# A change to a kernel

A Trainium2 kernel in raw Bass. Each change is traced through the code before it is run; then its result is given, and at the end why.

## The inputs

From the reference program:

~~~python
D_MODEL = 1024
BATCH = 1
SEQ = 256
DEPTH = 2
N_BRANCH = 4
MIX_W = D_MODEL // N_BRANCH
HEAD_DIM = 64
CONV_A_K = 31
NA_HEADS = MIX_W // HEAD_DIM
NA_ROWS = 8
NA_COLS = 16
GRID_W = 64
DIL_HEADS = MIX_W // HEAD_DIM
DIL_PAIRS = ((128, 1), (512, 4), (2048, 16))
SWA_Q_HEADS = MIX_W // HEAD_DIM
SWA_KV_HEADS = SWA_Q_HEADS // 2
SWA_WINDOW = 128
Q_BLOCK = 128
ROPE_THETA = 500000.0
ROPE_DIMS = HEAD_DIM // 4
D_FF = 2816
FFN_CONV_K = 3
EPS = 1e-6
NEG_INF = -1e30
IN_SIZES = (
    N_BRANCH * D_MODEL,
    2 * MIX_W,
    3 * NA_HEADS * HEAD_DIM,
    3 * DIL_HEADS * HEAD_DIM,
    SWA_Q_HEADS * HEAD_DIM,
    2 * SWA_KV_HEADS * HEAD_DIM,
)
N_IN = sum(IN_SIZES)
IN_SPLITS = [int(s) for s in np.cumsum(IN_SIZES)[:-1]]
CTX_LEN = 256
N_MOD = 9
D_MIX = 1024
F_GROUPS = 4
F_GROUP_DIM = 64
F_W = F_GROUPS * F_GROUP_DIM
CONV_HEADS = 4
CONV_HEAD_DIM = 64
CONV_W = CONV_HEADS * CONV_HEAD_DIM
CONV_K = 3
MLA_HEADS = 8
QK_NOPE = 64
QK_ROPE = 32
V_DIM = 64
OFF_F = 0
def setup_inputs(seed=0):
    out = dict(first_inputs(seed))
    for name, value in second_inputs(seed + 1).items():
        if name != "x":
            out[name + "_2"] = value
    return out
def setup_inputs(seed=0):
    import zlib
    import numpy as np
    out = dict(_drawn_inputs(seed))
    spreads = {}
    factors = {'g_mix': 3.826,
     'gate_b': 8.0,
     'a_conv_b': 5.487,
     'a_ln_g': 4.441,
     'a_ln_b': 8.0,
     'na_qn': 8.0,
     'na_kn': 8.0,
     'na_rpb': 3.624,
     'dil_qn': 8.0,
     'dil_kn': 8.0,
     'swa_qn': 8.0,
     'swa_kn': 8.0,
     'swa_sink': 8.0,
     'g_ffn': 2.687,
     'ffn_conv_b': 5.36,
     'ctx_2': 5.291,
     'ffn1_norm_2': 8.0,
     'mix_norm_2': 7.998,
     'q_norm_2': 64.0,
     'w_uq_2': 2.941,
     'kv_norm_2': 64.0,
     'ffn2_norm_2': 64.0,
     'final_norm_2': 8.162}
    for name, (base, spread) in spreads.items():
        noise = np.random.default_rng([zlib.crc32(name.encode()), seed]).standard_normal(out[name].shape)
        drawn = base * np.exp(spread * noise) if base else spread * noise
        out[name] = __import__('jax').numpy.asarray(drawn.astype(out[name].dtype))
    for name, factor in factors.items():
        out[name] = (out[name] * factor).astype(out[name].dtype)
    return out
~~~

## The kernel

This version passes the check below. Parts that the changes do not touch are left out, as marked.

~~~python
from contextlib import ExitStack
import numpy as np
import concourse.bass as bass
from concourse import mybir
ALU = mybir.AluOpType
ACT = mybir.ActivationFunctionType
F32 = mybir.dt.float32
F32R = mybir.dt.float32r
AX_X = mybir.AxisListType.X
P = 128
DEPTH = 2
D = 1024
# ... lines 13 to 15 left out
DH = 64
# ... lines 17 to 56 left out
def table_arrays():
# ... lines 58 to 60 left out
    t["heads"] = np.kron(np.eye(2), np.ones((DH, DH)))
# ... lines 62 to 64 left out
    cos, sin, rot = np.ones((DH, SEQ)), np.zeros((DH, SEQ)), np.zeros((DH, DH))
# ... lines 66 to 118 left out
def plan_stream(A):
# ... lines 120 to 129 left out
    for l in range(DEPTH):
# ... lines 131 to 135 left out
        ph.append(Phase(f"1.{l}.swq", 1, (DC, 256), 2,
                        [(lambda d, e=e: d[:, :, e * DH:(e + 1) * DH], cols(w, OFF_SWQ + h * DH, 0, DH))
# ... lines 138 to 140 left out
        def branch_half(e, wb=A["w_branch"][l]):
            def rows(j):
                j = BRANCH_ORDER[j]
                if j == BRANCHES - 1:
                    return wb[j][e * P:(e + 1) * P, :].rearrange("(c p) d -> p c d", p=DH)
                return wb[j].rearrange("(c p) d -> p c d", p=P)[e * DH:(e + 1) * DH]
            return (lambda d, e=e: d[e * DH:(e + 1) * DH]), rows
# ... lines 148 to 194 left out
        p.after = q
    ph[-1].after = None
    return ph, mod, order
def mod_sites():
# ... lines 199 to 205 left out
    for l in range(DEPTH):
# ... lines 207 to 210 left out
        sites += [(("pair", l, k), n) for k, n in enumerate(PAIR_MODS[l])]
# ... lines 212 to 221 left out
MADE = {lu: k for k, lu in enumerate(lu for key, us in SITES.items() if key[0] == "down" or key[1] in MADE_GAPS for lu in us)}
# ... lines 223 to 263 left out
def build(nc, A, out, tables, where):
# ... lines 265 to 286 left out
    for k in ("na_qn", "na_kn", "dil_qn", "dil_kn", "swa_qn", "swa_kn"):
        for l in range(DEPTH):
            column[(k, l)] = sum(r.shape[0] for r in rows) + l
        rows.append(A[k].rearrange("l (a d) -> l a d", a=1).broadcast_to([DEPTH, 2, DH]))
# ... lines 291 to 312 left out
    with ExitStack() as ctx:
# ... lines 314 to 433 left out
        op_ = psum("op", [P, 512])
# ... lines 435 to 483 left out
        s_ohi = sem("s_ohi")
        s_olo = sem("s_olo")
# ... lines 486 to 542 left out
        def f32(ap):
            return ap.bitcast(F32)
        def resid(c, seg):
            return (x, xc)[seg][:, c, :]
        def norm_x(nseg, gain, hi, lo, bias=None, gain_of=None):
            def g(c, seg):
                return gain_of(c, seg) if gain_of else pcol(gain, c)
            return dict(chunks=[[(resid(c, s), s * SEQ, SEQ) for s in range(nseg)] for c in range(DC)],
                        width=nseg * SEQ, mat=ones, scale=1.0 / D,
                        jobs=[(resid(c, s), s * SEQ, SEQ, g(c, s), bias(c, s) if bias else None,
                               hi[:, c, s * SEQ:(s + 1) * SEQ], lo[:, c, s * SEQ:(s + 1) * SEQ])
                             for c in range(DC) for s in range(nseg)])
        def norm_rows(src, n, width, gain, hi, lo, c0):
            return dict(chunks=[[(src[:, c, 0:width], 0, width)] for c in range(n)],
                        width=width, mat=ones, scale=1.0 / (n * P),
                        jobs=[(src[:, c, 0:width], 0, width, pcol(gain, c), None,
                               hi[:, c0 + c, 0:width], lo[:, c0 + c, 0:width]) for c in range(n)])
# ... lines 560 to 562 left out
        def norm_heads(l, p):
            pair = head_tiles(p)
            w = 256 * (2 if p < 5 else 1)
            return dict(chunks=[[(pair, 0, w)]], width=w, mat=heads, scale=1.0 / DH,
                        jobs=[(pair, 0, w, pcol((qk_gain[p], l)), None, pair, None)])
# ... lines 568 to 572 left out
        def pairs_block1(l):
            out_ = []
            for br in range(3):
                for i in range(2):
                    r = [slice(DH * e, DH * e + DH) for e in range(2)]
                    tq, tk = (4 * br + i, 4 * br + 2 + i) if br < 2 else (8 + i, 10)
                    vc = [256 * br + DH * (2 * i + e) if br < 2 else 512 + DH * e for e in range(2)]
                    ch = 2 * (br + 1) + i
                    same = tab(t1, BLOCK1, ("na_bias", "dil_bias", "swa_bias")[br])
                    out_.append(dict(
                        scores=[[(qk[r[e], tq, P * t:P * t + P], qk[r[e], tk, :]) for t in range(2)] for e in range(2)],
                        v=[[v1[:, kt, vc[e]:vc[e] + DH] for kt in range(2)] for e in range(2)],
# ... lines 585 to 587 left out
                        sink=[sink[:, l, h:h + 1] for h in (i, i + 2)] if br == 2 else None,
                        hi=br_hi[:, ch, :], lo=br_lo[:, ch, :]))
            return out_
        def pairs_block2(last):
            out_ = []
            h2_hi, h2_lo = h2[last]
            def score(h, q0, k0, n):
                r, rr = slice(DH * (h % 2), DH * (h % 2) + DH), slice(ROPE * (h % 4), ROPE * (h % 4) + ROPE)
                return [(qn[r, h // 2, q0:q0 + P], kn[r, h // 2, k0:k0 + n]),
                        (qrope[rr, h // 4, q0:q0 + P], krope[rr, k0:k0 + n])]
            for seg in range(1 if last else 2):
                for i in range(MLA_H // 2):
                    for tiles in (((0,), (1,)) if seg == 0 else ((0, 1),)):
                        q0 = seg * SEQ + P * tiles[0]
                        w = P * len(tiles)
                        out_.append(dict(
                            tiles=len(tiles),
                            scores=[[score(2 * i + e, seg * SEQ + P * t, seg * SEQ, 512 // len(tiles)) for t in tiles]
                                    for e in range(2)],
                            v=[[v2[:, 2 * seg + kt, VD * (2 * i + e):VD * (2 * i + e) + VD] for kt in range(512 // w)]
                               for e in range(2)],
                            w=w, hi=h2_hi[:, 4 + i, q0:q0 + w], lo=h2_lo[:, 4 + i, q0:q0 + w]))
# ... lines 610 to 615 stand in the diff
        def rope_done(l, p):
            return 4 * l + p - 1
        def rope2_done(l, k):
            return 4 * DEPTH + 2 * l + k + 1
        def c2_done(l):
            return sum(len(c2_parts(m)) for m in range(l + 1))
        def c2_parts(l):
            if l == DEPTH - 1:
                return [lambda v: v[:, 0:2, 0:SEQ]]
            return [lambda v, ch=ch: v[:, ch, :] for ch in range(2)]
        def final_bank(t, half):
            return ((ptp, rotp), sp_)[t][half]
        def norm_mod(l, i, nseg):
            h2_hi, h2_lo = h2[l == DEPTH - 1 and i > 0]
            spec = norm_x(nseg, None, h2_hi, h2_lo,
                          bias=lambda c, s: mods[:, l, 3 * i * DC + c, s:s + 1],
                          gain_of=lambda c, s: mod_gs[:, l, i, c, s:s + 1])
            if nseg == 2 and (l, i) != (0, 0):
                spec["two"] = [dict(chunks=[[(resid(c, s), s * SEQ, SEQ)] for c in range(DC)], off=s * SEQ, width=SEQ,
                                    bank=(stat, op_)[s], scale=spec["scale"], jobs=spec["jobs"][s::2]) for s in range(2)]
            return spec
        sg_conv = u1[:, :, 0:SEQ]
# ... lines 638 to 650 left out
        def mod_batches():
            given, free = {}, 0
            for key, us in SITES.items():
                bank = op_ if key[0] == "mid" else stat
# ... lines 655 to 786 left out
        def _(pe):
            n = Count()
            def turn(blocks):
# ... lines 790 to 792 left out
                for b, src in enumerate(blocks):
                    r = src.shape[0]
                    ins = pe.transpose((ptp, op_)[k % 2][:, b * P:b * P + r], src, ident[0:r, 0:r])
# ... lines 796 to 834 left out
            def parted(t, bank, other, weights, hi, lo, nk, spec):
                for seg in range(2):
                    cols = slice(seg * SEQ, (seg + 1) * SEQ)
                    for k in range(nk):
# ... lines 839 to 841 left out
                        to = (bank, other)[seg][:, cols]
                        pe.matmul(to, wh, hi[:, k, cols], start=(k == 0), stop=False)
                        pe.matmul(to, wh, lo[:, k, cols], start=False, stop=False)
                        ins = pe.matmul(to, wl, hi[:, k, cols], start=False, stop=(k == nk - 1))
                    ins.then_inc((s_accx, s_acc)[seg], 1)
            def unit(name, j, i, hi, lo, width, weights, c0=0, ring=2, upto=None, free=None):
# ... lines 848 to 850 left out
                for m in range(upto or ph.tiles):
# ... lines 852 to 868 left out
                    for k in range(ph.shape[0]):
                        wh, wl = weights(whi, s % 2, m, k), weights(wlo, s % 2, m, k)
                        pe.matmul(bank, wh, hi[:, c0 + k, 0:width], start=(k == 0), stop=False)
                        pe.matmul(bank, wh, lo[:, c0 + k, 0:width], start=False, stop=False)
                        ins = pe.matmul(bank, wl, hi[:, c0 + k, 0:width], start=False, stop=(k == ph.shape[0] - 1))
                    ins.then_inc(s_acc, 1)
            def first_units(name, hi, lo, width, fresh, ctx_behind=False):
# ... lines 876 to 878 left out
                for step in range(DC + lag):
                    if step < DC:
                        pe.wait_ge(s_hl, n("hl", fresh))
                    for e, k in ((0, step), (1, step - lag)):
# ... lines 883 to 890 left out
                        for m in range(2):
# ... lines 892 to 895 left out
                            pe.matmul(bank, wh, lo[:, k, 0:width], start=False, stop=False)
# ... lines 897 to 899 left out
                if ctx_behind:
                    for e in range(2):
                        for k in range(DC):
                            if e == 0:
                                pe.wait_ge(s_hl, n("hl", 1))
                            for m in range(2):
# ... lines 906 to 909 left out
                                pe.matmul(bank, wh, lo[:, k, SEQ:2 * SEQ], start=False, stop=False)
# ... lines 911 to 913 left out
            def down(name, hi, lo, width, c0, alo0, spec=None):
                ph = by_name[name]
                for j in range(DC):
# ... lines 917 to 919 left out
                    if spec and j == DC - 1:
                        pe.wait_ge(s_accfree, t - 2)
                        parted(t, down_bank(ph, j), ctx_bank(ph), lambda w, k: w[:, s % 2, k * P:(k + 1) * P], hi, lo, FH, spec)
                        continue
                    bank = down_bank(ph, j)[:, 0:width]
                    for k in range(FH):
# ... lines 926 to 929 left out
                        pe.matmul(bank, wh, lo[:, c0 + k, 0:width], start=False, stop=False)
# ... lines 931 to 935 left out
            def values(t, hi, lo, c0, nk, tok, wcols, slot, width):
# ... lines 937 to 940 left out
                for k in range(nk):
                    pe.matmul(bank, hi[:, c0 + k, cols], wcols(whi, slot, k), start=(k == 0), stop=False)
                    pe.matmul(bank, lo[:, c0 + k, cols], wcols(whi, slot, k), start=False, stop=False)
# ... lines 944 to 965 left out
            def head_weigh(a, job):
                b = n("job") + a
                pe.wait_ge(s_pts, b + 1)
                if b:
                    pe.wait_ge(s_olo, b)
                for kt in range(2):
                    for e in range(2):
                        ins = pe.matmul(op_[e * DH:(e + 1) * DH, 0:SEQ], job["v"][e][kt],
                                        prt1[:, e, kt * SEQ:(kt + 1) * SEQ], start=(kt == 0), stop=(kt == 1))
# ... lines 975 to 983 left out
            def rotate(l, p):
                pe.wait_ge(s_plain, 8 * l + p + 1)
                bank, w = rotp if p == 2 else op_, 512 if p < 5 else 256
                if p == 3:
                    pe.wait_ge(s_turned, n("turn"))
                if p == 4:
                    pe.wait_ge(s_olo, n("job") + 1)
# ... lines 991 to 994 left out
            def pair_scores(a, job):
                b = n("job") + a
                if b >= 2:
                    pe.wait_ge(s_exp, b - 1)
                w = 512 // job["tiles"]
                for t in range(job["tiles"]):
                    for term in range(2):
                        for e in range(2):
                            q_, k_ = job["scores"][e][t][term]
                            ins = pe.matmul(score_banks(b)[:, e * 512 + t * w:e * 512 + (t + 1) * w], q_, k_,
                                            start=(term == 0), stop=(term == 1))
                ins.then_inc(s_sc, 1)
            def pair_turn(a, job, last_):
                b = n("job") + a
                pe.wait_ge(s_prob, b + 1)
                if a < last_ - 1:
                    pe.wait_ge(s_pts, b)
                elif a == last_:
                    pe.wait_ge(s_pts, b - 1)
                to = turn_banks(b, a, last_ + 1)
                for e in range(2):
                    for c in range(4):
                        dst = e * 512 + ((c % 2) * 2 + c // 2 if job["tiles"] == 2 else c) * P
                        ins = pe.transpose(to[:, dst:dst + P], pr2[:, b % 2, e, c * P:(c + 1) * P], ident)
                ins.then_inc(s_pt, 1)
# ... lines 1020 to 1030 stand in the diff
                k = n("mod", 1) - 1
                g = mod_phases[l].g[u]
                pe.wait_ge(s_raw[g % RAW], mod_phases[l].landed[u])
                bank, e, free = mod_place[l, u]
                if e == 0 and free:
                    pe.wait_ge(s_modout, free)
                to = bank[:, 64 * e:64 * e + 64].rearrange("p (m i) -> p m i", m=2)
                for c in range(DC):
                    w = raw[:, g % RAW, c * 256:(c + 1) * 256].rearrange("p (m q i) -> p m q i", m=2, q=4)
                    for q in range(4):
                        ins = pe.matmul(to[32 * q:32 * q + 32, :, :], cond[:, c, :], w[:, :, q, :],
                                        start=(c == 0), stop=(c == DC - 1))
                ins.then_inc(s_modmm, 1)
            def made_unit(l, u):
                n("mod", 1)
                pe.wait_ge(s_msum, MADE[l, u] + 1)
                bank, e, free = mod_place[l, u]
                if e == 0 and free:
                    pe.wait_ge(s_modout, free)
                to = bank[:, 64 * e:64 * e + 64].rearrange("p (m i) -> p m i", m=2)
                for s in range(2):
                    w = sum_at(e)[:, s, :].rearrange("p (m q i) -> p m q i", m=2, q=4)
                    for q in range(4):
                        ins = pe.matmul(to[32 * q:32 * q + 32, :, :], pick[:, s, :], w[:, :, q, :],
# ... lines 1055 to 1075 left out
            for l in range(DEPTH):
# ... lines 1077 to 1175 left out
                for j in range(BRANCHES):
# ... lines 1177 to 1179 left out
                    else:
                        pe.wait_ge(s_olo, n("job") - len(pairs) + 2 * br)
# ... lines 1182 to 1216 left out
            for l in range(DEPTH):
# ... lines 1218 to 1298 left out
                        pe.matmul(acc[t % 2][:, 0:512], wh, h2_lo[:, 2 + k, :], start=False, stop=False)
                        ins = pe.matmul(acc[t % 2][:, 0:512], wl, h2_hi[:, 2 + k, :], start=False, stop=(k == 1))
                    ins.then_inc(s_acc, 1)
                for tok in range(4):
                    values(ph.t0 + 4 + tok, h2_hi, h2_lo, 2, 2, tok,
                           lambda w, s_, k: w[:, s_, k * D + 512:(k + 1) * D], s, 512)
                pe.wait_ge(s_accfree, by_name[nm + "ukv"].t0)
                pe.wait_ge(s_roped, rope2_done(l, 0))
                for m in range(2):
                    ins = pe.matmul(rotp[:, m * SEQ:(m + 1) * SEQ], tab(t2, BLOCK2, "rot2"), qrope[:, m, 0:SEQ],
                                    start=True, stop=True)
                ins.then_inc(s_rot, 1)
                n("rot", 1)
                for lu in SITES["mid", l, 1 if last else 2]:
                    mod_unit(*lu)
                pairs = pairs_block2(last)
                pe.wait_ge(s_roped, rope2_done(l, 1))
                pe.wait_ge(s_f1e, 2 * n("four"))
                pe.wait_ge(s_f2lo, n("four"))
                pe.wait_ge(s_flat, n("norm"))
                pe.wait_ge(s_accfree, by_name[nm + "ukv"].t0 + 8)
                pair_scores(0, pairs[0])
                end = len(pairs) - 1
                for k in range(end):
                    pair_scores(k + 1, pairs[k + 1])
                    if k >= 2:
                        pair_weigh(k - 2, pairs[k - 2])
                    for lu in SITES["pair", l, k]:
# ... lines 1327 to 1339 stand in the diff
                    mod_unit(*lu)
                n("job", len(pairs))
                pe.wait_ge(s_olo, n("job"))
                pe.wait_ge(s_c2lo, c2_done(l))
                for j in range(4):
                    unit(nm + "out", j, None, h2_hi, h2_lo, T, plain(256), upto=1 if j == 3 and not last else None)
                spec = norm_mod(l, 2, 1 if last else 2)
                if not last:
                    ph = by_name[nm + "out"]
                    t, s = ph.t0 + DC - 1, ph.s0 + 3
                    pe.wait_ge(s_accfree, t - 1)
                    parted(t, bank_of(ph, 3, 1), ctx_bank(ph), lambda w, k: w[:, s % 2, k * 256 + P:(k + 1) * 256],
                           h2_hi, h2_lo, DC, spec)
                ffn(nm + "ffn2", 1 if last else 2, spec, None if last else norm_mod(l + 1, 0, 2))
            pe.wait_ge(s_pts, n("job"))
            pe.wait_ge(s_accfree, phases[-1].t0 + DC - 2)
            def final_turn(c):
                pe.wait_ge(s_fin, c + 1)
                for t in range(2):
                    ins = pe.transpose(final_bank(t, c // 4)[:, c % 4 * P:c % 4 * P + P], fin[:, c, t * P:(t + 1) * P], ident)
                ins.then_inc(s_fturn, 1)
            for c in range(DC - 2):
                final_turn(c)
            pe.wait_ge(s_sum, n("sum", DC - 1))
# ... lines 1364 to 1373 left out
        def _(act):
# ... lines 1375 to 1381 left out
            def copy(out_, in_, **kw):
                return act.activation(out_, in_, ACT.Copy, **kw)
            def round_next(name, j, i):
                ph = by_name[name]
                to, e = next_unit(ph, j)
                if to is None:
                    return
                s, el, slot = ph.s0 + j + 1, to.el, to.g[e] % RAW
                act.wait_ge(s_raw[slot], at(to.landed[e], 0, i, 4 * ph.loads))
                if s >= 2:
                    act.wait_ge(s_acc, at(ph.t0, j, i, ph.tiles))
                if to.halved.get(e):
                    half = el // 2
                    copy(whi[:, s % 2, 0:half], raw[:, slot, 0:half]).then_inc(s_half, 1)
                    copy(whi[:, s % 2, half:el], raw[:, slot, half:el]).then_inc(s_hi, 1)
                    return
                copy(whi[:, s % 2, 0:el], raw[:, slot, 0:el]).then_inc(s_hi, 1)
            def turned(dst):
                k = n("turn", 1)
                act.wait_ge(s_turn, k)
                src = (ptp, op_)[k % 2]
# ... lines 1403 to 1406 left out
                copy(dst, src).then_inc(s_turned, 1)
            def products(l, u):
# ... lines 1409 to 1412 left out
                for s, to in enumerate((prod, raw[:, g % RAW, :])):
                    for c in range(DC):
                        cols = slice(c * 256, c * 256 + 256)
                        ins = act.activation(to[:, cols], raw[:, g % RAW, cols], ACT.Identity, scale=cond[:, c, s:s + 1])
# ... lines 1417 to 1422 left out
            def round_second(ph, part):
# ... lines 1424 to 1429 left out
                copy(whi[:, s % 2, cols], raw[:, slot, cols]).then_inc((s_half, s_hi)[part], 1)
# ... lines 1431 to 1486 left out
            def round_norm(spec, between=None):
                for e, (src, lo_, w, g_, b_, hi, lo) in enumerate(spec["jobs"]):
                    if between:
                        between(e)
                    if lo is None:
# ... lines 1492 to 1495 left out
                    if b_ is None:
                        copy(hi, v).then_inc(s_hh, 1)
# ... lines 1498 to 1511 left out
            def tile_out(t, dst, w, **kw):
                act.wait_ge(s_acc, t + 1)
                src = acc[t % 2][:, 0:w]
                return copy(dst, src, **kw)
# ... lines 1516 to 1532 left out
            def head_turned(a):
# ... lines 1534 to 1536 left out
                    act.wait_ge(s_o, b)
                copy(prt1[:, :, :], turns[:, :].rearrange("p (e k) -> p e k", e=2)).then_inc(s_pts, 1)
            def head_hi(a, job):
                b = n("job") + a
                act.wait_ge(s_o, b + 1)
                copy(job["hi"], op_[:, 0:SEQ]).then_inc(s_ohi, 1)
            def pair_exps(a, job):
                b = n("job") + a
                act.wait_ge(s_peak, b + 1)
                if b >= 2:
                    act.wait_ge(s_pt, b - 1)
                w = 512 // job["tiles"]
                for e in range(2):
                    for t in range(job["tiles"]):
                        i = e * job["tiles"] + t
                        ins = act.activation(pr2[:, b % 2, e, t * w:(t + 1) * w],
                                             score_banks(b)[:, e * 512 + t * w:e * 512 + (t + 1) * w], ACT.Exp,
                                             bias=npeak2[:, b % 2, i:i + 1], scale=MLA_SCALE,
                                             accum_out=psm2[:, b % 2, i:i + 1])
                ins.then_inc(s_exp, 1)
            def pair_turned(a, last_):
                b = n("job") + a
                act.wait_ge(s_pt, b + 1)
                if b >= 2:
                    act.wait_ge(s_o, b - 1)
                copy(prt2[:, b % 2, :, :], turn_banks(b, a, last_ + 1)[:, :].rearrange("p (e k) -> p e k", e=2)).then_inc(s_pts, 1)
# ... lines 1563 to 1569 stand in the diff
            load_sqrt()
            for c in range(0, DC, 2):
                k = n("turn", 1)
                act.wait_ge(s_turned, k)
                if c >= 4:
                    act.wait_ge(s_sum, c - 2)
                act.activation(sq[:, (k - 1) % 2, :].rearrange("p (a b) -> p a b", a=2), x[:, c:c + 2, :],
                               ACT.Square).then_inc(s_sq, 2)
            n("sum", 8)
            act.wait_ge(s_raw[0], phases[0].landed[0])
            half = phases[0].el // 2
            for part in range(2):
                cols = slice(part * half, part * half + half)
                copy(whi[:, 0, cols], raw[:, 0, cols]).then_inc((s_half, s_hi)[part], 1)
            take_root(norm_x(1, ("g_mix", 0), h1_hi, h1_lo))
            turned_rows(blocks_turned[0])
            for l in range(DEPTH):
                nm = f"1.{l}."
                def second_unit(e):
                    if e in (3, 5):
                        round_second(phases[0], e // 2 - 1)
                round_norm(norm_x(1, ("g_mix", l), h1_hi, h1_lo), None if l else second_unit)
                ph = by_name[nm + "glu"]
# ... lines 1593 to 1672 left out
                copy(br_hi[:, 0:2, :], y1[:, :, :], scale=0.5).then_inc(s_yhi, 1)
# ... lines 1674 to 1676 left out
                for q in range(DC // 2):
# ... lines 1678 to 1681 left out
                    copy(h1_hi[:, 2 * q:2 * q + 2, :], gates[:, c:c + 2, :], scale=0.5).then_inc(s_mixhi, 1)
# ... lines 1683 to 1688 left out
                for j, i in steps(act, FC, 2):
# ... lines 1690 to 1693 left out
                    if j >= 2:
                        act.wait_ge(s_af, at(FC * l - 1, j, i))
                        dst = a1_hi[:, j - 2, :] if i is None else a1_hi[:, bass.ds(i * 4 + (j - 2), 1), :].rearrange("p a t -> p (a t)")
                        copy(dst, af1[:, j % 2, :]).then_inc(s_ahi, 1)
# ... lines 1698 to 1707 left out
                for j in (FC, FC + 1):
                    act.wait_ge(s_af, FC * l + j - 1)
                    copy(a1_hi[:, j - 2, :], af1[:, j % 2, :]).then_inc(s_ahi, 1)
# ... lines 1711 to 1725 left out
            for l in range(DEPTH):
# ... lines 1727 to 1762 left out
                def in_out(j):
                    for m in range(2):
                        act.wait_ge(s_acc, ph.t0 + 2 * j + m + 1)
                        bank = bank_of(ph, j, m, 4)[:, 0:T]
                        if j == 2:
                            copy(u2[:, m, 0:nseg, 1:1 + SEQ], bank.rearrange("p (s t) -> p s t", s=nseg)).then_inc(s_accfree, 1)
                        else:
                            copy((fr, cb)[j][:, m, 0:T], bank).then_inc(s_accfree, 1)
# ... lines 1771 to 1808 left out
                for seg in range(nseg):
                    f = n("four", 1)
                    for ch in range(2):
                        act.wait_ge(s_f1, 2 * (f - 1) + ch + 1)
                        if f > 1:
                            act.wait_ge(s_f2, f - 1)
                        copy(fab[:, ch, :, :], sp_[ch][:, :].rearrange("p (a b) -> p a b", a=2)).then_inc(s_f1e, 1)
                    if seg == 0:
                        take_root(kv_norm)
                    if seg == nseg - 1:
                        round_norm(kv_norm)
                    act.wait_ge(s_f2, f)
                    copy(h2_hi[:, 0:2, seg * SEQ:(seg + 1) * SEQ], ptp[:, :].rearrange("p (a b) -> p a b", a=2))\
                        .then_inc(s_f2hi, 1)
                for j in range(2):
                    round_next(nm + "uq", j, None)
                    ph = by_name[nm + "uq"]
                    for m in range(3):
                        dst = qn[:, 2 * j + m, 0:T] if m < 2 else qrope[:, j, 0:T]
                        tile_out(ph.t0 + 3 * j + m, dst, T).then_inc(s_accfree, 1)
                round_next(nm + "ukv", 0, None)
                ph = by_name[nm + "ukv"]
                for m in range(8):
                    tile_out(ph.t0 + m, kn[:, m, :] if m < 4 else v2[:, m - 4, :], 512).then_inc(s_accfree, 1)
                convs = c2_parts(l)
                pairs = pairs_block2(last)
                act.wait_ge(s_c2, n("c2", len(convs)))
                end = len(pairs) - 1
                for k in range(end):
# ... lines 1838 to 1848 stand in the diff
                pair_hi(end - 1, pairs[end - 1])
                pair_hi(end, pairs[end])
                n("job", len(pairs))
                ns = 1 if last else 2
                spec = norm_mod(l, 2, ns)
                out_squares(nm + "out", spec)
                last_square(spec, by_name[nm + "ffn2.up0"])
                if last:
                    ffn(nm + "ffn2", ns, spec, 2, norm_final(), None)
                else:
                    ffn(nm + "ffn2", ns, spec, 2, norm_mod(l + 1, 0, 2), by_name[f"2.{l + 1}.ffn1.up0"])
            p_ = phases[-1]
            act.wait_ge(s_accfree, p_.t0 + p_.n * p_.tiles)
            square(norm_final(), DC - 1)
            act.wait_ge(s_tok, 1)
            act.wait_ge(s_rstd, n("norm"))
            act.activation(few[:, 0:4], stat[:, 0:4], ACT.Sqrt, bias=eps[:, 0:1], scale=1.0 / D).then_inc(s_tokroot, 1)
            act.wait_ge(s_tokinv, 1)
            for half in range(2):
                act.wait_ge(s_fturn, 4 * half + 4)
                act.activation(ostage[:, 0, half * 512:half * 512 + 512], final_bank(0, half), ACT.Identity,
                               scale=inv[:, 0:1]).then_inc(s_tile_act, 1)
        @block.vector
        def _(dve):
            n = Count()
            def settle():
                dve.drain()
            def rest_next(name, j, i):
                ph = by_name[name]
                to, e = next_unit(ph, j)
                if to is None:
                    return
                s, el, slot = ph.s0 + j + 1, to.el, to.g[e] % RAW
                if to.halved.get(e):
                    half = el // 2
                    dve.wait_ge(s_half, n("half", 1))
                    dve.tensor_tensor(wlo[:, s % 2, 0:half], raw[:, slot, 0:half], f32(whi[:, s % 2, 0:half]), ALU.subtract)
                    dve.wait_ge(s_hi, ph.s0 + j + 2)
                    dve.tensor_tensor(wlo[:, s % 2, half:el], raw[:, slot, half:el], f32(whi[:, s % 2, half:el]),
                                      ALU.subtract).then_inc(s_lo, 1)
                    return
                dve.wait_ge(s_hi, at(ph.s0 + 2, j, i))
                dve.tensor_tensor(wlo[:, s % 2, 0:el], raw[:, slot, 0:el], f32(whi[:, s % 2, 0:el]),
                                  ALU.subtract).then_inc(s_lo, 1)
# ... lines 1893 to 1897 left out
            def rest_second(ph, part):
# ... lines 1899 to 1904 left out
                dve.tensor_tensor(wlo[:, s % 2, cols], raw[:, slot, cols], f32(whi[:, s % 2, cols]), ALU.subtract)\
# ... lines 1906 to 1925 left out
            def scale_norm(spec, flat=False, second=None, between=None):
# ... lines 1927 to 1938 left out
                def rest(job, k):
                    src, lo_, w, g_, b_, hi, lo = job
                    v = hf[:, (k - 1) % 2, 0:w]
                    dve.wait_ge(s_hh, k)
                    if b_ is None:
                        dve.tensor_tensor(lo, v, f32(hi), ALU.subtract).then_inc(s_hl, 1)
                    else:
                        dve.scalar_tensor_tensor(lo, v, b_, f32(hi), ALU.add, ALU.subtract).then_inc(s_hl, 1)
                for e, job in enumerate(spec["jobs"]):
                    src, lo_, w, g_, b_, hi, lo = job
# ... lines 1949 to 1953 left out
                    if lo is None:
# ... lines 1955 to 1983 left out
            def head_peaks(a, job):
# ... lines 1985 to 1987 left out
                dve.scalar_tensor_tensor(both, both, DH ** -0.5, job["bias"], ALU.mult, ALU.add)
# ... lines 1989 to 2018 left out
            def head_lo(a, job):
                b = n("job") + a
                dve.wait_ge(s_ohi, b + 1)
                dve.tensor_tensor(job["lo"], op_[:, 0:SEQ], f32(job["hi"]), ALU.subtract).then_inc(s_olo, 1)
            def rope_heads(p):
                tiles = 2 if p < 5 else 1
                bank = rotp if p == 2 else op_
                pair = qk[:, 2 * p:2 * p + tiles, :]
# ... lines 2027 to 2032 left out
                dve.tensor_tensor(pair, pair, c_, ALU.mult)
                settle()
                dve.tensor_tensor(pair, pair, rt, ALU.add).then_inc(s_roped, 1)
            def tilt(l, h):
                mask = tab(t1, BLOCK1, "na_bias").rearrange("p (a c) -> p a c", a=1).broadcast_to([P, 8, GRID_W])
                dve.wait_ge(s_flip, 4 * l + h + 1)
                dve.tensor_tensor(rpb[:, h, :].rearrange("p (b c) -> p b c", c=GRID_W),
                                  sp_[h % 2][:, :].rearrange("p (b c) -> p b c", c=GRID_W), mask, ALU.add).then_inc(s_rpbm, 1)
            def pair_peaks(a, job):
                b = n("job") + a
                seg = 2 * job["tiles"]
                dve.wait_ge(s_sc, b + 1)
                dve.tensor_reduce(peak2[:, b % 2, 0:seg], score_banks(b)[:, :].rearrange("p (s k) -> p s k", s=seg), AX_X, ALU.max)
                settle()
                dve.tensor_scalar(npeak2[:, b % 2, 0:seg], peak2[:, b % 2, 0:seg], -MLA_SCALE, None, ALU.mult)\
                   .then_inc(s_peak, 1)
            def pair_normalise(a, job):
                b = n("job") + a
                seg, w = 2 * job["tiles"], 512 // job["tiles"]
                dve.wait_ge(s_exp, b + 1)
                dve.reciprocal(rsum2[:, b % 2, 0:seg], psm2[:, b % 2, 0:seg])
                settle()
                for i in range(seg):
                    e, t = divmod(i, job["tiles"])
                    pr = pr2[:, b % 2, e, t * w:(t + 1) * w]
                    ins = dve.tensor_scalar(pr, pr, rsum2[:, b % 2, i:i + 1], None, ALU.mult)
                ins.then_inc(s_prob, 1)
# ... lines 2060 to 2066 stand in the diff
                if e == 0:
                    dve.wait_ge(s_modmm, mod_at(mod_phases[l], u))
                both = prod, raw[:, mod_phases[l].g[u] % RAW, :]
                for half in (1024, 512):
                    for v in both:
                        dve.tensor_tensor(v[:, 0:half], v[:, 0:half], v[:, half:2 * half], ALU.add)
                    settle()
                for s, v in enumerate(both):
                    ins = dve.tensor_tensor(sum_at(e)[:, s, :], v[:, 0:256], v[:, 256:512], ALU.add)
                ins.then_inc(s_msum, 1)
            def mod_out(key):
                batch = SITES.get(key, [])
                if not batch:
                    return
                k = len(batch)
                dve.wait_ge(s_modmm, n("mod", k))
                to, b = (root.rearrange("p (b k) -> p b k", b=1), 0) if batch[0] in MADE else (mod_t, n("modt", 1) % 2)
                dve.transpose(to[:, b, 0:64 * k], mod_place[batch[0]][0][:, 0:64 * k])
                settle()
                for l in range(DEPTH):
                    at_ = [(e, u) for e, (l_, u) in enumerate(batch) if l_ == l]
                    if not at_:
                        continue
                    (e, u), w = at_[0], len(at_)
                    first = column[("b_mod_2", l)] + 2 * u
                    ins = dve.tensor_tensor(mods[:, l, 2 * u:2 * u + 2 * w, :],
                                            to[:, b, 64 * e:64 * e + 64 * w]
                                            .rearrange("p (m s) -> p m s", m=2 * w)[:, :, 0:2],
                                            par[:, first:first + 2 * w].rearrange("p (m a) -> p m a", a=1)
                                            .broadcast_to([P, 2 * w, 2]), ALU.add)
                ins.then_inc(s_modout, k)
                for l, u in batch:
                    if u % MOD_GROUP == 2 * MOD_GROUP // 3 - 1:
                        mod_gains(l, u // MOD_GROUP)
                    if u % MOD_GROUP == MOD_GROUP - 1:
                        settle()
                        s_i = u // MOD_GROUP
                        dve.tensor_scalar(mod_gates[:, l, s_i, :, :], mods[:, l, (3 * s_i + 2) * DC:(3 * s_i + 3) * DC, :],
                                          1.0 if s_i == 1 else 0.5, None, ALU.mult)
                        settle()
# ... lines 2107 to 2114 left out
            for c in range(0, DC, 2):
                k = c // 2 + 1
                dve.wait_ge(s_turn, k)
                dve.tensor_copy(x[:, c:c + 2, :], (ptp, op_[:, :])[k % 2].rearrange("p (a b) -> p a b", a=2)).then_inc(s_turned, 1)
# ... lines 2119 to 2135 left out
            def head_low(part):
                cols = slice(part * half // 2, (part + 1) * half // 2)
                return dve.tensor_tensor(wlo[:, 0, cols], raw[:, 0, cols], f32(whi[:, 0, cols]), ALU.subtract)
# ... lines 2139 to 2142 left out
            def first_low(e):
                if e == 3:
                    dve.wait_ge(s_hi, 1)
                    dve.tensor_tensor(wlo[:, 0, half:2 * half], raw[:, 0, half:2 * half], f32(whi[:, 0, half:2 * half]),
                                      ALU.subtract).then_inc(s_lo, 1)
# ... lines 2148 to 2150 left out
            for l in range(DEPTH):
# ... lines 2152 to 2156 left out
                mod_out(("gap", nm + "glu"))
# ... lines 2158 to 2222 left out
                for k in range(1, len(pairs)):
# ... lines 2224 to 2230 left out
                    mod_out(("slot", l, k - 1))
# ... lines 2232 to 2261 left out
                dve.scalar_tensor_tensor(br_lo[:, 0:2, :], y1[:, :, :], 0.5, f32(br_hi[:, 0:2, :]),
                                         ALU.mult, ALU.subtract).then_inc(s_ylo, 1)
                mod_out(("slot", l, len(pairs) - 1))
# ... lines 2265 to 2267 left out
                def mixed(q):
                    dve.wait_ge(s_mixhi, DC // 2 * l + q + 1)
                    dve.scalar_tensor_tensor(h1_lo[:, 2 * q:2 * q + 2, :], total(q), 0.5, f32(h1_hi[:, 2 * q:2 * q + 2, :]),
                                             ALU.mult, ALU.subtract).then_inc(s_mixlo, 2)
# ... lines 2272 to 2293 left out
                mod_out(("branch", l))
# ... lines 2295 to 2309 left out
                mod_out(("gap", nm + "up"))
# ... lines 2311 to 2314 left out
                def rest_a(j, i):
                    hi, lo = ((w[:, j, :] if i is None else w[:, bass.ds(i * 4 + j, 1), :].rearrange("p a t -> p (a t)"))
                              for w in (a1_hi, a1_lo))
                    dve.tensor_tensor(lo, af1[:, j % 2, :], f32(hi), ALU.subtract).then_inc(s_alo, 1)
# ... lines 2319 to 2358 left out
            for l in range(DEPTH):
# ... lines 2360 to 2380 left out
                def ffn(name, nseg, spec, s_i, after, after_ph):
# ... lines 2382 to 2385 left out
                    mod_out(("gap", name + ".up0"))
                    T = nseg * SEQ
                    for h in range(2):
# ... lines 2389 to 2394 left out
                        for j, i in steps(dve, FH, FH if made else 2):
# ... lines 2396 to 2407 left out
                            dve.tensor_tensor(part(a2_lo, j, i), af2[:, b, 0:T], f32(hi), ALU.subtract).then_inc(s_alo, 1)
# ... lines 2409 to 2411 left out
                        for j, i in steps(dve, DC):
# ... lines 2413 to 2418 left out
                            if j == DOWN_BEHIND:
                                mod_out(("down", f"{name}.down{h}"))
# ... lines 2421 to 2431 left out
                mod_out(("gap", nm + "in"))
# ... lines 2433 to 2450 left out
                for seg in range(nseg):
                    if seg == nseg - 1:
                        scale_norm(kv_norm, flat=True)
                    mod_out(("mid", l, seg))
# ... lines 2455 to 2457 left out
                    dve.tensor_tensor(h2_lo[:, 0:2, c], ptp[:, :].rearrange("p (a b) -> p a b", a=2),
                                      f32(h2_hi[:, 0:2, c]), ALU.subtract).then_inc(s_f2lo, 1)
# ... lines 2460 to 2468 left out
                rest_next(nm + "uq", 1, None)
                rest_next(nm + "ukv", 0, None)
                dve.wait_ge(s_rot, n("rot", 1))
                b2 = lambda v: v.rearrange("p (a t) -> p a t", a=1).broadcast_to([P, 2, SEQ])
                qx = qrope[:, :, 0:SEQ]
                settle()
                rt = hf[:, 0, :].rearrange("p (a t) -> p a t", a=2)
                dve.tensor_tensor(rt, rotp[:, :].rearrange("p (a t) -> p a t", a=2), b2(sin_), ALU.mult)
                dve.tensor_tensor(qx, qx, b2(cos_), ALU.mult)
                settle()
                dve.tensor_tensor(qx, qx, rt, ALU.add).then_inc(s_roped, 1)
                settle()
                mod_out(("mid", l, nseg))
                dve.wait_ge(s_accfree, by_name[nm + "ukv"].t0 + 8)
                convs = c2_parts(l)
                def conv_lo(part):
                    dve.wait_ge(s_c2hi, n("c2lo", 1))
                    dve.tensor_tensor(part(h2_lo[:, 2:4, :]), part(cb), f32(part(h2_hi[:, 2:4, :])), ALU.subtract)\
                       .then_inc(s_c2lo, 1)
                pairs = pairs_block2(last)
                end = len(pairs) - 1
                for k in range(end):
# ... lines 2491 to 2509 stand in the diff
                ns = 1 if last else 2
                spec = norm_mod(l, 2, ns)
                for j in range(4):
                    rest_next(nm + "out", j, None)
                    if j:
                        add_square(spec, 2 * j - 2)
                        add_square(spec, 2 * j - 1)
                    for m in range(2):
                        if j == 3 and m == 1 and not last:
                            late_ctx = add_parted(ph, bank_of(ph, j, m), 1)
                            continue
                        add_gated(ph.t0 + 2 * j + m, bank_of(ph, j, m), 2 * j + m, 1, nseg)
                        if j == 3:
                            add_square(spec, 6 + m)
                if last:
                    rest_second(by_name[nm + "ffn2.up0"], 0)
                    ffn(nm + "ffn2", ns, spec, 2, norm_final(), None)
                else:
                    late_ctx = ffn(nm + "ffn2", ns, spec, 2, norm_mod(l + 1, 0, 2), by_name[f"2.{l + 1}.ffn1.up0"])
            dve.wait_ge(s_tokroot, 1)
            dve.reciprocal(inv[:, 0:4], few[:, 0:4]).then_inc(s_tokinv, 1)
            settle()
# ... lines 2532 to 2556 left out
~~~

## The check

Each version is built for the chip and then run in the instruction-level simulator with its race detector on. The run must end, and the outputs must be finite and agree with the reference within bounds. A version can fail by a data race, a semaphore race, a deadlock, NaN or inf, wrong values, a read of memory that it has not written, or a refusal by the build. The simulator fills memory that was never written with NaN and refuses most reads of bytes that still belong to an earlier tile.

## Change 1, to the kernel above

~~~diff
--- before.py
+++ after.py
@@ -610,6 +610,8 @@
             return out_
         def score_banks(b):
             return (sp2, acc2)[b % 2]
+        def weighed(b, w):
+            return op_[:, b % 2 * 256:b % 2 * 256 + w]
         def turn_banks(b, a, job_n):
             return score_banks(b) if a == job_n - 2 else turns
         row_turns = len(blocks_turned)
@@ -1020,11 +1022,11 @@
             def pair_weigh(a, job):
                 b = n("job") + a
                 pe.wait_ge(s_pts, b + 1)
-                pe.wait_ge(s_olo, b)
+                pe.wait_ge(s_olo, b - 1)
                 w = job["w"]
                 for kt in range(512 // w):
                     for e in range(2):
-                        ins = pe.matmul(op_[e * DH:(e + 1) * DH, 0:w], job["v"][e][kt],
+                        ins = pe.matmul(weighed(b, w)[e * DH:(e + 1) * DH, :], job["v"][e][kt],
                                         prt2[:, b % 2, e, kt * w:(kt + 1) * w], start=(kt == 0), stop=(kt == 512 // w - 1))
                 ins.then_inc(s_o, 1)
             def mod_unit(l, u):
@@ -1327,13 +1329,13 @@
                         mod_unit(*lu)
                     if k >= 1:
                         pair_turn(k - 1, pairs[k - 1], end)
-                pair_turn(end - 1, pairs[end - 1], end)
-                pair_weigh(end - 2, pairs[end - 2])
                 for lu in SITES["pair", l, end]:
                     mod_unit(*lu)
-                pair_turn(end, pairs[end], end)
+                pair_turn(end - 1, pairs[end - 1], end)
                 for lu in SITES["pair", l, len(pairs)][:TAIL_MODS]:
                     mod_unit(*lu)
+                pair_weigh(end - 2, pairs[end - 2])
+                pair_turn(end, pairs[end], end)
                 pair_weigh(end - 1, pairs[end - 1])
                 pair_weigh(end, pairs[end])
                 for lu in SITES["pair", l, len(pairs)][TAIL_MODS:]:
@@ -1563,7 +1565,7 @@
             def pair_hi(a, job):
                 b = n("job") + a
                 act.wait_ge(s_o, b + 1)
-                copy(job["hi"], op_[:, 0:job["w"]]).then_inc(s_ohi, 1)
+                copy(job["hi"], weighed(b, job["w"])).then_inc(s_ohi, 1)
             def turned_rows(blocks):
                 turned(par[:, blocks[0] * P:min((blocks[-1] + 1) * P, n_rows)])
             act.wait_ge(s_eps, 1)
@@ -1838,11 +1840,12 @@
                     pair_exps(k, pairs[k])
                     if k >= 2:
                         pair_hi(k - 2, pairs[k - 2])
-                    if k >= 1:
+                    if 1 <= k < end - 1:
                         pair_turned(k - 1, end)
                     if 0 <= k - 1 < len(convs):
                         copy(convs[k - 1](h2_hi[:, 2:4, :]), convs[k - 1](cb)).then_inc(s_c2hi, 1)
                 pair_exps(end, pairs[end])
+                pair_turned(end - 2, end)
                 pair_turned(end - 1, end)
                 pair_hi(end - 2, pairs[end - 2])
                 pair_turned(end, end)
@@ -2060,7 +2063,7 @@
             def pair_lo(a, job):
                 b = n("job") + a
                 dve.wait_ge(s_ohi, b + 1)
-                dve.tensor_tensor(job["lo"], op_[:, 0:job["w"]], f32(job["hi"]), ALU.subtract).then_inc(s_olo, 1)
+                dve.tensor_tensor(job["lo"], weighed(b, job["w"]), f32(job["hi"]), ALU.subtract).then_inc(s_olo, 1)
             def add_products(l, u):
                 e = mod_place[l, u][1]
                 dve.wait_ge(s_prod, MADE[l, u] + 1)
@@ -2491,19 +2494,19 @@
                     pair_peaks(k, pairs[k])
                     if k >= 1:
                         pair_normalise(k - 1, pairs[k - 1])
-                    if k >= 2:
+                    if 2 <= k < end - 1:
                         pair_lo(k - 2, pairs[k - 2])
                     mod_out(("pair", l, k - 1))
                     if 0 <= k - 2 < len(convs):
                         conv_lo(convs[k - 2])
                 pair_peaks(end, pairs[end])
                 pair_normalise(end - 1, pairs[end - 1])
+                pair_lo(end - 3, pairs[end - 3])
+                mod_out(("pair", l, end - 1))
                 pair_normalise(end, pairs[end])
-                pair_lo(end - 2, pairs[end - 2])
-                mod_out(("pair", l, end - 1))
+                for k in (end - 2, end - 1, end):
+                    pair_lo(k, pairs[k])
                 mod_out(("pair", l, end))
-                pair_lo(end - 1, pairs[end - 1])
-                pair_lo(end, pairs[end])
                 mod_out(("pair", l, len(pairs)))
                 n("job", len(pairs))
                 ph = by_name[nm + "out"]
~~~

### Trace

1. Hunks in order.
- `weighed(b, w)` is new: columns `b % 2 * 256` to that plus `w` of `op_`.
- `pair_weigh` writes that half. Its wait drops from `s_olo >= b` to `s_olo >= b - 1`.
- PE tail becomes: mods of site `end`, turn(end-1), first tail mods, weigh(end-2), turn(end), weigh(end-1), weigh(end).
- `pair_hi` (ACT) and `pair_lo` (DVE) read the half.
- ACT: turned(end-2) moves out of the loop to after exps(end).
- DVE: lo(end-3) moves after normalise(end-1). `mod_out(end-1)` moves before normalise(end). lo(end-2), lo(end-1) and lo(end) now precede `mod_out(end)`.

2. Size and legality. `op_ = psum("op", [P, 512])` is 512 fp32 = 2048 bytes, one bank. `w` is 128 for one tile and 256 for two, so the halves are columns 0..255 and 256..511. The largest slice ends at 512. Matmul writes PSUM, while ACT and DVE read it, each with one PSUM operand. `w` and the shapes of `job["hi"]` agree. Nothing here is refused.

3. Does `start=(kt == 0)` harm the other half? The Trainium skill's PSUM page says the first matmul clears written-bits over the whole bank for its quadrants, but not data. Partitions 0..63 and 64..127 are separate quadrants. All `kt` of job b are issued before job b+1, so no group stays open across the clear. The values of the other half survive.

4. Does the same half get overwritten early? weigh(b) needs `s_olo >= b - 1`, which means lo of job b-2 is complete. That is the previous user of the same parity. The byte ranges are therefore guarded.

5. First trip. `b = n("job") + a`, and block 1 already contributed six jobs per layer, twelve in all, so b starts at 12 and the wait is 11. At a=0, `op_` may have held the "mid" mod batch. DVE reads that in `mod_out(("mid", l, nseg))` before its `pair_peaks(0)`. weigh(0) follows peaks(0) through exp, normalise, turn and `s_pts`. Ordered.

6. Middle trip, a=4 (b=16), for the whole bank rather than bytes. PE k=6 runs scores(7), then weigh(4), with `s_pts >= 17` and `s_olo >= 15`. The second releases after lo of job 14 (a=2). What about job 15 (a=3)?
- hi(3): ACT at k=5 runs exps(5), hi(3), turned(4). The `s_pts` increment for a=4 comes from turned(4), behind hi(3) in ACT's FIFO, so hi(3) is covered.
- lo(3): DVE at k=5 runs peaks(5), normalise(4), lo(3). PE's turn(4) waits for `s_prob` from normalise(4), ahead of lo(3), and for `s_pts` from turned(3), which does not need lo(3).
No wait of weigh(4) reaches lo(3). The old `pe.wait_ge(s_olo, b)` = 16 was exactly that edge.

7. Does disjoint column range excuse this? The PSUM page says collision is by bank and 32-partition quadrant: a TensorE write and a VectorE or ScalarE read in the same bank and quadrant raise it even at different columns. weigh(4) writes partitions 0..127 of `op_`, and lo(3) reads `weighed(b, w)`, also 0..127 of `op_`. All four quadrants coincide. This is an unordered bank conflict.

8. Tail, layer 0. `pairs_block2` gives 8 + 4 = 12 jobs, so end = 11. ACT order: exps(11), turned(9), turned(10), hi(9), turned(11). PE order: turn(10), weigh(9), turn(11), weigh(10). weigh(10) needs `s_pts` of turned(10), which now stands before hi(9), and `s_olo` up to lo(8). turn(11) needs turned(9) and normalise(11). So neither hi(9) on ACT nor lo(9) on DVE is ordered with weigh(10). Both hi(9) and weigh(10) become available after weigh(9), with only the transposes of turn(11) between them on PE. DVE also issues lo(9) right after normalise(11), the instruction that releases turn(11). The conflict is close in time here, not just formally open. In addition, ACT's hi(10) may read `op_` beside DVE's lo(9). The page counts read against read as well.

9. Transpose buffers. turn(10) uses score banks, with exps(10) finished through `s_prob`. turn(11) uses `turns` and waits `s_pts >= b - 1`, turned(9) complete. `prt2[b % 2]` in turned(b) waits `s_o >= b - 1`. For turned(9) that is weigh(7), and for turned(10) weigh(8). These reuses are ordered.

10. Can the moved ACT and DVE work hang? exps(11) needs peaks(11). DVE reaches it after normalise(10-1=9) and `mod_out(("pair", l, 9))`, whose units PE issues at k=9. weigh(8) at PE k=10 needs turned(8), ACT k=9, which still satisfies `k < end - 1` = 10. lo(8) needs hi(8), ACT k=10. The job chain itself moves.

11. Could the mod units close a cycle? First tail mods stand before weigh(11) on PE and wait `s_modout` for `free`. `mod_out(("pair", l, end))` now stands after lo(11), which needs weigh(11). If site `end` is nonempty and the tail batch's `free` counts it, PE and DVE wait for each other. The values of `PAIR_MODS`, `TAIL_MODS` and the rest of `mod_batches` are left out, so this stays a possibility, not a finding. It would be met only in the tail, after the middle trips of step 6.

12. Weighing. Values and bytes stay right by steps 3 and 4, so wrong numbers are unlikely. The missing order between a TensorE write and the DVE or ACT read of bank `op_` is certain from the printed waits. It appears in the middle trips and again, tighter, in the tail. A deadlock through `mod_out(end)` ranks second, as it depends on unseen tables. Expected: the run is stopped for a PSUM bank conflict on `op_`, between `pair_weigh` of one job and `pair_lo` or `pair_hi` of the job before.

Verdict before the run: it fails with a data race (chance of passing: 17 in 100).

### Result

The version failed with a data race.

~~~text
PsumBankConflict: PSUM bank conflict (core 0): PE WRITE(op) and the earlier DVE READ(op) both use PSUM bank 7, partitions 0-31, and nothing orders them: the earlier instruction is DVE instruction #1395 and engine PE is only synchronized with DVE instructions through #1394.
Prior Instruction I-23546 : DVE TensorTensor wait:S[s_ohi]>=13 out=[dt.float32r@h2_set+6144:[[8320, 128], [1, 128]]] in=[dt.float32@op_set:[[512, 128], [1, 128]], dt.float32@h2_set+2048:[[8320, 128], [1, 128]]] op=AluOpType.subtract  update:S[s_olo]++1
Current Instruction I-10467 :  PE Matmult wait:S[s_olo]>=12 out=[dt.float32@op_set+256:[[512, 64], [1, 128]]] in=[dt.float32@prt2_set+1024:[[2048, 128], [1, 128]], dt.float32@v2_set:[[2048, 128], [1, 64]]] start_tensor_calc=True stop_tensor_calc=False tile_size=(128, 64) tile_position=(0, 0) 
~~~

## Why change 1 failed

Another version passed the same check. Against the failing version (the hunks that bear on the fault; 5 others are left out):

~~~diff
--- before.py
+++ after.py
@@ -610,8 +610,8 @@
             return out_
         def score_banks(b):
             return (sp2, acc2)[b % 2]
-        def weighed(b, w):
-            return op_[:, b % 2 * 256:b % 2 * 256 + w]
+        def weighed(b, a, last_, w):
+            return (score_banks(b + 1) if a == last_ - 1 else op_)[:, 0:w]
         def turn_banks(b, a, job_n):
             return score_banks(b) if a == job_n - 2 else turns
         row_turns = len(blocks_turned)
@@ -1019,14 +1019,15 @@
                         dst = e * 512 + ((c % 2) * 2 + c // 2 if job["tiles"] == 2 else c) * P
                         ins = pe.transpose(to[:, dst:dst + P], pr2[:, b % 2, e, c * P:(c + 1) * P], ident)
                 ins.then_inc(s_pt, 1)
-            def pair_weigh(a, job):
+            def pair_weigh(a, job, last_):
                 b = n("job") + a
                 pe.wait_ge(s_pts, b + 1)
-                pe.wait_ge(s_olo, b - 1)
+                pe.wait_ge(s_olo, b - 1 if a >= last_ - 1 else b)
                 w = job["w"]
+                to = weighed(b, a, last_, w)
                 for kt in range(512 // w):
                     for e in range(2):
-                        ins = pe.matmul(weighed(b, w)[e * DH:(e + 1) * DH, :], job["v"][e][kt],
+                        ins = pe.matmul(to[e * DH:(e + 1) * DH, :], job["v"][e][kt],
                                         prt2[:, b % 2, e, kt * w:(kt + 1) * w], start=(kt == 0), stop=(kt == 512 // w - 1))
                 ins.then_inc(s_o, 1)
             def mod_unit(l, u):
@@ -1562,10 +1563,10 @@
                 if b >= 2:
                     act.wait_ge(s_o, b - 1)
                 copy(prt2[:, b % 2, :, :], turn_banks(b, a, last_ + 1)[:, :].rearrange("p (e k) -> p e k", e=2)).then_inc(s_pts, 1)
-            def pair_hi(a, job):
+            def pair_hi(a, job, last_):
                 b = n("job") + a
                 act.wait_ge(s_o, b + 1)
-                copy(job["hi"], weighed(b, job["w"])).then_inc(s_ohi, 1)
+                copy(job["hi"], weighed(b, a, last_, job["w"])).then_inc(s_ohi, 1)
             def turned_rows(blocks):
                 turned(par[:, blocks[0] * P:min((blocks[-1] + 1) * P, n_rows)])
             act.wait_ge(s_eps, 1)
@@ -2060,10 +2061,10 @@
                     pr = pr2[:, b % 2, e, t * w:(t + 1) * w]
                     ins = dve.tensor_scalar(pr, pr, rsum2[:, b % 2, i:i + 1], None, ALU.mult)
                 ins.then_inc(s_prob, 1)
-            def pair_lo(a, job):
+            def pair_lo(a, job, last_):
                 b = n("job") + a
                 dve.wait_ge(s_ohi, b + 1)
-                dve.tensor_tensor(job["lo"], weighed(b, job["w"]), f32(job["hi"]), ALU.subtract).then_inc(s_olo, 1)
+                dve.tensor_tensor(job["lo"], weighed(b, a, last_, job["w"]), f32(job["hi"]), ALU.subtract).then_inc(s_olo, 1)
             def add_products(l, u):
                 e = mod_place[l, u][1]
                 dve.wait_ge(s_prod, MADE[l, u] + 1)
~~~

The message pairs two consecutive jobs. The matmul waits `s_olo>=12`, so b = 13 (a = 1), and writes `op_set+256`. The DVE subtract waits `s_ohi>=13`, so b = 12 (a = 0), and reads `op_set` from column 0. Change 1 put both halves in one bank and lowered the wait to `pe.wait_ge(s_olo, b - 1)`. A count of 12 is complete before `pair_lo` of job 12. PE's other waits reach DVE only through #1394, and the read is #1395.

The deciding rule is that two engines on one PSUM bank and quadrant need an order even at disjoint columns. The PSUM page and the message both give it. In the passing kernel `pe.wait_ge(s_olo, b)` gave that order.

The repair restores `b` for all but the last two jobs. It places job end-1 in `score_banks(b + 1)`. The last job returns to `op_` after waiting for `b - 1`, so `pair_lo(end - 2, ...)`, the previous reader of `op_`, has finished. This is a cure: the order is real, and the overlap left is between different banks. By the PSUM page a chip would be harmed whenever the two accesses overlap: error 1004 and mostly wrong data for the reader. Chip behaviour was not run.

The trace in hindsight. Steps 6 and 7 decided it: the lowered wait lets job b be weighed before `pair_lo` of job b-1 ends, and disjoint columns do not excuse that. Step 6 traced a = 4; the reported pair is a = 0 and a = 1.

Step 8 is false in "which now stands before hi(9)": `pair_turned(end - 1, end)` already preceded `pair_hi(end - 2, ...)` before the change. The `s_olo` wait protected it. Its tail conflicts are absent from the passing version, where job 10 uses a score bank.

Step 11 rested on left-out mod tables. The hunks shown of the passing version do not touch that order of mod units and `mod_out(("pair", l, end))`, but five hunks are left out, so its run does not by itself settle the doubt about deadlock. Step 6's denial of any wait also passes over left-out mod sites.

To carry over. When a PSUM buffer is split into halves and a wait is relaxed by one job, check whether both halves share a bank and quadrant. If they do, the neighbouring job's read on another engine still needs an order before the write.
